# Rescheduling the TensorE transposes of normalised token tiles between the two output projections (wo, mo) and the products that follow them (mq, MLP up)

A Trainium2 kernel in raw Bass, reviewed for correctness before it was run.

## The reference

~~~python
import math
import jax, jax.numpy as jnp
from jax import lax
import numpy as np
D_MODEL = 1024
BATCH = 1
SEQ = 1024
DEPTH = 1
MEM_LEN = 256
D_MIX = D_MODEL
D_SSD = D_MIX // 2
SSD_HEAD_DIM = 64
SSD_HEADS = D_SSD // SSD_HEAD_DIM
SSD_GROUPS = 2
SSD_STATE = 128
CONV_WIDTH = 4
CHUNK = 128
D_XBC = D_SSD + 2 * SSD_GROUPS * SSD_STATE
D_DIFF = D_MIX - D_SSD
DIFF_HEAD_DIM = 64
DIFF_HEADS = D_DIFF // (2 * DIFF_HEAD_DIM)
Q_BLOCK = 128
ROPE_THETA = 10000.0
D_IN = D_SSD + D_XBC + SSD_HEADS + 3 * D_DIFF
MEM_HEADS = 4
MEM_HEAD_DIM = D_MODEL // MEM_HEADS
D_FF = 4 * D_MODEL
NORM_EPS = 1e-6
kernel_name = "hybrid_ssd_diffattn_memxattn_sqrelu"
def rms_norm(x, g, eps=NORM_EPS):
    xf = x.astype(jnp.float32)
    y = xf * lax.rsqrt(jnp.mean(xf * xf, axis=-1, keepdims=True) + eps)
    return (y * g.astype(jnp.float32)).astype(x.dtype)
def rope_tables(positions, dim):
    inv = ROPE_THETA ** (-jnp.arange(0, dim, 2, dtype=jnp.float32) / dim)
    ang = positions.astype(jnp.float32)[..., None] * inv
    ang = jnp.concatenate([ang, ang], axis=-1)
    return jnp.cos(ang), jnp.sin(ang)
def apply_rope(x, cos, sin):
    extra = x.ndim - 3
    shp = cos.shape[:2] + (1,) * extra + cos.shape[-1:]
    cos, sin = cos.reshape(shp), sin.reshape(shp)
    x1, x2 = jnp.split(x, 2, axis=-1)
    rot = jnp.concatenate([-x2, x1], axis=-1)
    return (x * cos + rot * sin).astype(x.dtype)
def ssd_chunked_scan(xs, dt, a, bm, cm):
    Bsz, L, H, P = xs.shape
    G, N = SSD_GROUPS, SSD_STATE
    R = H // G
    nc = L // CHUNK
    f32 = jnp.float32
    xdt = (xs.astype(f32) * dt[..., None]).reshape(Bsz, nc, CHUNK, G, R, P)
    da = (dt * a).reshape(Bsz, nc, CHUNK, G, R)
    bc = bm.astype(f32).reshape(Bsz, nc, CHUNK, G, N)
    cc = cm.astype(f32).reshape(Bsz, nc, CHUNK, G, N)
    cum = jnp.cumsum(da, axis=2)
    causal = jnp.tril(jnp.ones((CHUNK, CHUNK), dtype=bool))
    seg = cum[:, :, :, None] - cum[:, :, None, :]
    decay = jnp.exp(jnp.where(causal[None, None, :, :, None, None], seg, -jnp.inf))
    cb = jnp.einsum('bclgn,bcsgn->bclsg', cc, bc)
    y_diag = jnp.einsum('bclsg,bclsgr,bcsgrp->bclgrp', cb, decay, xdt)
    to_end = jnp.exp(cum[:, :, -1:] - cum)
    chunk_states = jnp.einsum('bclgn,bclgr,bclgrp->bcgrpn', bc, to_end, xdt)
    chunk_decay = jnp.exp(cum[:, :, -1])
    def carry_state(h, inp):
        s_c, d_c = inp
        return h * d_c[..., None, None] + s_c, h
    h0 = jnp.zeros((Bsz, G, R, P, N), f32)
    _, h_in = lax.scan(carry_state, h0,
                       (jnp.moveaxis(chunk_states, 1, 0), jnp.moveaxis(chunk_decay, 1, 0)))
    h_in = jnp.moveaxis(h_in, 0, 1)
    y_off = jnp.einsum('bclgn,bcgrpn,bclgr->bclgrp', cc, h_in, jnp.exp(cum))
    return (y_diag + y_off).reshape(Bsz, L, H, P).astype(xs.dtype)
def ssd_mixer(z, xbc, dt_raw, conv_w, conv_b, dt_bias, a_log, d_skip, norm_w):
    Bsz, L, _ = z.shape
    xbc = lax.conv_general_dilated(
        xbc, conv_w, window_strides=(1,), padding=[(CONV_WIDTH - 1, 0)],
        dimension_numbers=('NWC', 'WIO', 'NWC'), feature_group_count=D_XBC)
    xbc = jax.nn.silu(xbc + conv_b)
    xs, bm, cm = jnp.split(xbc, [D_SSD, D_SSD + SSD_GROUPS * SSD_STATE], axis=-1)
    xs = xs.reshape(Bsz, L, SSD_HEADS, SSD_HEAD_DIM)
    bm = bm.reshape(Bsz, L, SSD_GROUPS, SSD_STATE)
    cm = cm.reshape(Bsz, L, SSD_GROUPS, SSD_STATE)
    dt = jax.nn.softplus((dt_raw + dt_bias).astype(jnp.float32))
    a = -jnp.exp(a_log.astype(jnp.float32))
    y = ssd_chunked_scan(xs, dt, a, bm, cm)
    y = (y + d_skip[:, None] * xs).reshape(Bsz, L, D_SSD)
    return rms_norm(y * jax.nn.silu(z), norm_w)
def diff_attention(q, k, v, cos, sin, lam, subln_w, lambda_init):
    Bsz, L, _ = q.shape
    q = apply_rope(q.reshape(Bsz, L, DIFF_HEADS, 2, DIFF_HEAD_DIM), cos, sin)
    k = apply_rope(k.reshape(Bsz, L, DIFF_HEADS, 2, DIFF_HEAD_DIM), cos, sin)
    q = q.transpose(0, 2, 3, 1, 4)
    k = k.transpose(0, 2, 3, 1, 4)
    v = v.reshape(Bsz, L, DIFF_HEADS, 2 * DIFF_HEAD_DIM).transpose(0, 2, 1, 3)
    scale = DIFF_HEAD_DIM ** -0.5
    key_pos = jnp.arange(L)
    def block(i):
        start = i * Q_BLOCK
        qb = lax.dynamic_slice_in_dim(q, start, Q_BLOCK, axis=3)
        s = jnp.einsum('bhcqd,bhckd->bhcqk', qb, k,
                       preferred_element_type=jnp.float32) * scale
        causal = (start + jnp.arange(Q_BLOCK))[:, None] >= key_pos[None, :]
        s = jnp.where(causal, s, -jnp.inf)
        p = jax.nn.softmax(s, axis=-1)
        attn = p[:, :, 0] - lam * p[:, :, 1]
        return jnp.einsum('bhqk,bhkv->bhqv', attn.astype(v.dtype), v)
    o = lax.map(block, jnp.arange(L // Q_BLOCK))
    o = o.transpose(1, 0, 3, 2, 4).reshape(Bsz, L, DIFF_HEADS, 2 * DIFF_HEAD_DIM)
    o = rms_norm(o, subln_w) * (1.0 - lambda_init)
    return o.reshape(Bsz, L, D_DIFF)
def cross_attention(h, mem_h, wq, wk, wv, wo):
    Bsz, L, _ = h.shape
    M = mem_h.shape[1]
    q = (h @ wq).reshape(Bsz, L, MEM_HEADS, MEM_HEAD_DIM)
    k = (mem_h @ wk).reshape(Bsz, M, MEM_HEADS, MEM_HEAD_DIM)
    v = (mem_h @ wv).reshape(Bsz, M, MEM_HEADS, MEM_HEAD_DIM)
    s = jnp.einsum('bqhd,bkhd->bhqk', q, k,
                   preferred_element_type=jnp.float32) * (MEM_HEAD_DIM ** -0.5)
    p = jax.nn.softmax(s, axis=-1)
    o = jnp.einsum('bhqk,bkhd->bqhd', p.astype(v.dtype), v).reshape(Bsz, L, D_MODEL)
    return o @ wo
def setup_inputs(seed: int = 0) -> dict:
    key = jax.random.key(seed)
    ks = jax.random.split(key, 32)
    f32 = jnp.float32
    def nrm(k, shape, scale):
        return jax.random.normal(k, shape, f32) * scale
    def gain(k, dim):
        return 1.0 + nrm(k, (DEPTH, dim), 0.02)
    x = nrm(ks[0], (BATCH, SEQ, D_MODEL), 1.0)
    mem = nrm(ks[1], (BATCH, MEM_LEN, D_MODEL), 1.0)
    offset = jax.random.randint(ks[2], (BATCH, 1), 0, 1024, dtype=jnp.int32)
    positions = offset + jnp.arange(SEQ, dtype=jnp.int32)[None, :]
    dt0 = jnp.exp(jax.random.uniform(ks[3], (DEPTH, SSD_HEADS), f32,
                                     math.log(1e-3), math.log(1e-1)))
    dt_bias = dt0 + jnp.log(-jnp.expm1(-dt0))
    a_log = jnp.log(jax.random.uniform(ks[4], (DEPTH, SSD_HEADS), f32, 1.0, 16.0))
    return {
        "x": x,
        "mem": mem,
        "positions": positions,
        "norm_mix_pre": gain(ks[5], D_MODEL),
        "norm_mix_post": gain(ks[6], D_MODEL),
        "norm_mem_q": gain(ks[7], D_MODEL),
        "norm_mem_kv": gain(ks[8], D_MODEL),
        "norm_mem_post": gain(ks[9], D_MODEL),
        "norm_mlp_pre": gain(ks[10], D_MODEL),
        "norm_mlp_post": gain(ks[11], D_MODEL),
        "w_in": nrm(ks[12], (DEPTH, D_MODEL, D_IN), D_MODEL ** -0.5),
        "conv_w": nrm(ks[13], (DEPTH, CONV_WIDTH, 1, D_XBC), CONV_WIDTH ** -0.5),
        "conv_b": nrm(ks[14], (DEPTH, D_XBC), 0.02),
        "dt_bias": dt_bias,
        "a_log": a_log,
        "d_skip": 1.0 + nrm(ks[15], (DEPTH, SSD_HEADS), 0.1),
        "ssd_norm_w": gain(ks[16], D_SSD),
        "lambda_q1": nrm(ks[17], (DEPTH, DIFF_HEAD_DIM), 0.1),
        "lambda_k1": nrm(ks[18], (DEPTH, DIFF_HEAD_DIM), 0.1),
        "lambda_q2": nrm(ks[19], (DEPTH, DIFF_HEAD_DIM), 0.1),
        "lambda_k2": nrm(ks[20], (DEPTH, DIFF_HEAD_DIM), 0.1),
        "subln_w": gain(ks[21], 2 * DIFF_HEAD_DIM),
        "w_out": nrm(ks[22], (DEPTH, D_MIX, D_MODEL), D_MIX ** -0.5),
        "w_mq": nrm(ks[23], (DEPTH, D_MODEL, D_MODEL), D_MODEL ** -0.5),
        "w_mk": nrm(ks[24], (DEPTH, D_MODEL, D_MODEL), D_MODEL ** -0.5),
        "w_mv": nrm(ks[25], (DEPTH, D_MODEL, D_MODEL), D_MODEL ** -0.5),
        "w_mo": nrm(ks[26], (DEPTH, D_MODEL, D_MODEL), D_MODEL ** -0.5),
        "w_up": nrm(ks[27], (DEPTH, D_MODEL, D_FF), D_MODEL ** -0.5),
        "w_down": nrm(ks[28], (DEPTH, D_FF, D_MODEL), D_FF ** -0.5),
    }
def reference(x, mem, positions, norm_mix_pre, norm_mix_post, norm_mem_q, norm_mem_kv,
              norm_mem_post, norm_mlp_pre, norm_mlp_post, w_in, conv_w, conv_b, dt_bias,
              a_log, d_skip, ssd_norm_w, lambda_q1, lambda_k1, lambda_q2, lambda_k2,
              subln_w, w_out, w_mq, w_mk, w_mv, w_mo, w_up, w_down):
    cos, sin = rope_tables(positions, DIFF_HEAD_DIM)
    split_at = [D_SSD, D_SSD + D_XBC, D_SSD + D_XBC + SSD_HEADS,
                D_SSD + D_XBC + SSD_HEADS + D_DIFF,
                D_SSD + D_XBC + SSD_HEADS + 2 * D_DIFF]
    for l in range(DEPTH):
        lambda_init = 0.8 - 0.6 * math.exp(-0.3 * l)
        h = rms_norm(x, norm_mix_pre[l])
        z, xbc, dt_raw, q, k, v = jnp.split(h @ w_in[l], split_at, axis=-1)
        y_ssd = ssd_mixer(z, xbc, dt_raw, conv_w[l], conv_b[l], dt_bias[l], a_log[l],
                          d_skip[l], ssd_norm_w[l])
        lam = (jnp.exp(jnp.sum(lambda_q1[l].astype(jnp.float32) * lambda_k1[l]))
               - jnp.exp(jnp.sum(lambda_q2[l].astype(jnp.float32) * lambda_k2[l]))
               + lambda_init)
        y_diff = diff_attention(q, k, v, cos, sin, lam, subln_w[l], lambda_init)
        mixed = jnp.concatenate([y_ssd, y_diff], axis=-1) @ w_out[l]
        x = x + rms_norm(mixed, norm_mix_post[l])
        h = rms_norm(x, norm_mem_q[l])
        mem_h = rms_norm(mem, norm_mem_kv[l])
        c = cross_attention(h, mem_h, w_mq[l], w_mk[l], w_mv[l], w_mo[l])
        x = x + rms_norm(c, norm_mem_post[l])
        h = rms_norm(x, norm_mlp_pre[l])
        m = jnp.square(jax.nn.relu(h @ w_up[l])) @ w_down[l]
        x = x + rms_norm(m, norm_mlp_post[l])
    return x
_drawn_inputs = setup_inputs
def setup_inputs(seed=0):
    import zlib
    import numpy as np
    out = dict(_drawn_inputs(seed))
    spreads = {}
    factors = {'norm_mix_post': 3.719,
     'norm_mem_q': 4.745,
     'norm_mem_kv': 3.369,
     'norm_mem_post': 16.381,
     'norm_mlp_pre': 58.689,
     'norm_mlp_post': 80.791,
     'conv_b': 3.514,
     'd_skip': 3.306,
     'ssd_norm_w': 5.194,
     'lambda_k1': 4.727,
     'lambda_q2': 5.271,
     'lambda_k2': 7.813,
     'subln_w': 6.129}
    for name, (base, spread) in spreads.items():
        noise = np.random.default_rng([zlib.crc32(name.encode()), seed]).standard_normal(out[name].shape)
        drawn = base * np.exp(spread * noise) if base else spread * noise
        out[name] = __import__('jax').numpy.asarray(drawn.astype(out[name].dtype))
    for name, factor in factors.items():
        out[name] = (out[name] * factor).astype(out[name].dtype)
    return out
~~~

## The kernel before

This version passed the check below.

Parts that the change does not touch are left out, as marked.

~~~python
import math
from contextlib import ExitStack
import concourse.bass as bass
import numpy as np
from concourse import mybir
F32 = mybir.dt.float32
F32R = mybir.dt.float32r
BF16 = mybir.dt.bfloat16
I32 = mybir.dt.int32
ALU = mybir.AluOpType
ACT = mybir.ActivationFunctionType
AX = mybir.AxisListType
P = 128
T = 1024
D = 1024
NT = T // P
KD = D // P
MEM = 256
MT = MEM // P
D_SSD = 512
XBC = 1024
SSD_H = 8
DH = 4
MH = 4
FF = 4096
EPS = 1e-6
LAMBDA_INIT = 0.8 - 0.6 * math.exp(-0.3 * 0)
THETA = 10000.0
HALF_DIM = 32
NEG = -1e30
UC = 256
UE = KD * UC
COL_Z, COL_XBC, COL_DT = 0, D_SSD, D_SSD + XBC
COL_Q = COL_DT + SSD_H
COL_K, COL_V = COL_Q + 512, COL_Q + 1024
TWO_PI_A = 6.28125
TWO_PI_B = 0.0019350051879882812
TWO_PI_C = 3.0199159795074593e-07
ROUND = 1.5 * 2.0 ** 23
PI_SAFE = 3.1415925
PROJ = [("xbc", 4, 4), ("dt", 2, 0), ("v", 8, 2), ("q", 8, 2), ("k", 8, 2), ("z", 8, 2),
        ("mk", 2, 4), ("mv", 2, 4), ("wo", 8, 4), ("mq", 4, 4), ("mo", 8, 4)]
def proj_tables():
    first, unit, steps, u = {}, {}, [], 0
    for name, per, n in PROJ:
        first[name], unit[name] = len(steps), u
        steps += [(name, s) for s in range(per * max(n, 1))]
        u += n
    return first, unit, steps, u
STEP0, UNIT0, STEPS, N_UNITS = proj_tables()
PER_UNIT = {name: per for name, per, _ in PROJ}
XBC_ORDER = [(0, 0), (1, 0), (0, 1), (1, 1)] + [(m, half) for m in range(2, KD) for half in range(2)]
XBC_CONV = {2: 0, 3: 1, **{2 * m + 1: m for m in range(2, KD)}}
OUT_ORDER = ([(u, i) for u in range(2) for i in range(NT)] + [(2, 0), (2, 1), (2, 2)]
             + [x for i in range(NT - 3) for x in ((3, i), (2, i + 3))] + [(3, i) for i in range(NT - 3, NT)])
OUT_COMPLETE = [OUT_ORDER.index((3, i)) for i in range(NT)]
OUT_UNIT_END = [max(n for n, x in enumerate(OUT_ORDER) if x[0] == u) + 1 for u in range(4)]
OUT_SPLIT = {0: 2, 4: 3, 8: 4, 12: 5, 16: 6, 17: 7, OUT_UNIT_END[2]: 8, OUT_UNIT_END[2] + 1: 9}
OUT_TR = {OUT_COMPLETE[i + 2]: i for i in range(5)}
Y_DONE = 57
SSD_FIRST = {5 + 5 * c: c for c in range(NT)}
SSD_MID = {n + 1: c for n, c in SSD_FIRST.items()}
SSD_LAST = {n + 3: c for n, c in SSD_FIRST.items()}
TR_IN, TR_MEM, TR_MIX, TR_Q, TR_MLP = 0, 8, 10, 18, 26
def tr_bank(n):
    return 2 * (n - TR_MEM) if TR_MEM <= n < TR_MIX else 4 + 2 * (n % 2)
POWS = ([("in", i) for i in range(NT)] + [("y", i) for i in range(NT)] + [("mem", i) for i in range(MT)]
        + [("o", i) for i in range(NT)])
SQUARES = [x for x in POWS if x[0] != "o"]
for _a, _b in (("wo", "q"), ("mo", "mlp")):
    for _t in range(NT + 2):
        POWS += [(_b, _t - 2)] * (_t >= 2) + [(_a, _t)] * (_t < NT)
        SQUARES += [(_a, _t)] * (_t < NT) + [(_b, _t - 1)] * (1 <= _t <= NT)
POWS += [("down", i) for i in range(NT)]
SQUARES += [("down", i) for i in range(NT)]
SQ = {what: n for n, what in enumerate(SQUARES)}
POW = {what: n for n, what in enumerate(POWS)}
COL = {}
for _what in POWS:
    COL[_what] = sum(DH if x[0] == "o" else 1 for x in COL)
N_COLS = len(POWS) + NT * (DH - 1)
def build(nc, t, out):
    ctx = ExitStack()
    with ctx:
        base = (nc.sbuf_base + 63) // 64 * 64
        place = {}
        size = {"OPH": 32768, "OPL": 32768, "WH": 16384, "WL": 16384, "RAW": 8192, "X": 32768,
                "Q": 16384, "K": 16384, "V": 16384, "TMP": 16384, "GA": 4096, "GB": 4096, "MISC": 8192}
        for region, n in size.items():
            place[region] = base
            base += n
        rest = [base]
        def at(name, region, offset, shape, dt=F32):
            return nc.alloc_sbuf_tensor_at(name, shape, dt, offset=place[region] + offset)
        def small(name, shape, dt=F32):
            n = 4 if dt in (F32, F32R, I32) else 2
            for s in shape[1:]:
                n *= s
            r = nc.alloc_sbuf_tensor_at(name, shape, dt, offset=rest[0])
            rest[0] += (n + 31) // 32 * 32
            return r
        def sem(name):
            return ctx.enter_context(nc.semaphore(name))
        oph = at("oph", "OPH", 0, [P, KD, T], F32R)
        opl = at("opl", "OPL", 0, [P, KD, T], F32R)
        wh = at("wh", "WH", 0, [P, 2, UE], F32R)
        wl = at("wl", "WL", 0, [P, 2, UE], F32R)
        raw = at("raw", "RAW", 0, [P, 2, UE // 2])
        mix = at("mix", "X", 0, [P, KD, T])
        resid = at("resid", "X", 0, [P, NT, D])
        x_in = at("x_in", "V", 0, [P, 4, D])
        h_in = at("h_in", "K", 8192, [P, 2, D])
        xpre = at("xpre", "Q", 0, [P, 2, T + 4])
        rope_t = at("rope_t", "K", 0, [P, 4, NT, HALF_DIM])
        xdt = at("xdt", "TMP", 7168, [P, 512])
        xdt_end = at("xdt_end", "TMP", 9216, [P, 512])
        x_skip = at("x_skip", "TMP", 11264, [P, 512])
        b_cb = at("b_cb", "TMP", 13312, [P, 4, P])
        decay = at("decay", "GA", 0, [P, SSD_H, P])
        cb_decay = at("cb_decay", "GB", 0, [P, SSD_H, P])
        conv_rows = at("conv_rows", "TMP", 13312, [P, P])
        pos_i = at("pos_i", "TMP", 13824, [P, P], I32)
        pos_rows = at("pos_rows", "TMP", 14336, [P, P])
        state = at("state", "TMP", 0, [P, 512])
        y_off = at("y_off", "TMP", 2048, [P, 512])
        roped = at("roped", "TMP", 4096, [P, 2, UC])
        rope_b = at("rope_b", "TMP", 6144, [P, UC])
        silu_z = at("silu_z", "TMP", 7168, [P, 2, UC])
        junk = at("junk", "TMP", 9216, [P, D])
        qt = at("qt", "Q", 0, [P, DH, T])
        kt = at("kt", "K", 0, [P, DH, T])
        vt = at("vt", "V", 0, [P, NT, 512])
        probs = at("probs", "OPH", 0, [P, 2, 2, T])
        probs_t = at("probs_t", "OPH", 16384, [P, 2, NT, P])
        memh = at("memh", "TMP", 0, [P, KD, MEM], F32R)
        meml = at("meml", "MISC", 0, [P, KD, MEM], F32R)
        m_in = at("m_in", "OPL", 0, [P, 2, D])
        h_mem = at("h_mem", "OPL", 8192, [P, 2, D])
        m_junk = at("m_junk", "OPL", 16384, [P, D])
        kmt = at("kmt", "V", 0, [P, KD, MEM])
        vm = at("vm", "V", 8192, [P, MT, D])
        proj_out = at("proj_out", "Q", 0, [P, NT, D])
        qct = at("qct", "Q", 0, [P, KD, T])
        h_tok = at("h_tok", "TMP", 0, [P, 2, D])
        mprobs = at("mprobs", "TMP", 0, [P, 2, MH, MEM])
        mprobs_t = at("mprobs_t", "TMP", 8192, [P, 2, MH * MT, P])
        uh = at("uh", "V", 0, [P, 2, 2, T], F32R)
        ul = at("ul", "TMP", 0, [P, 2, 2, T], F32R)
        relu_u = at("relu_u", "MISC", 0, [P, 2, 512])
        sq_u = at("sq_u", "MISC", 4096, [P, 2, 512])
        junk2 = at("junk2", "MISC", 0, [P, D])
        cos_t = at("cos_t", "MISC", 0, [P, NT, HALF_DIM])
        sin_t = at("sin_t", "MISC", 1024, [P, NT, HALF_DIM])
        nsin_t = at("nsin_t", "MISC", 2048, [P, NT, HALF_DIM])
        dts = [at(f"dts{n}", "MISC", 3072 + 256 * n, [P, NT, SSD_H]) for n in range(9)]
        ncum = dts[3]
        ssd_w = at("ssd_w", "MISC", 5376, [P, 512])
        gain_a = at("gain_a", "GA", 0, [P, D])
        gain_b = at("gain_b", "GB", 0, [P, D])
        ident = small("ident", [P, P])
        tri = small("tri", [P, P])
        ones = small("ones", [P, P])
        ident_b = small("ident_b", [P, P], BF16)
        mask_q = small("mask_q", [P, P], BF16)
        mask_s = small("mask_s", [P, 4, P], BF16)
        inv = small("inv", [P, HALF_DIM])
        conv_wb = small("conv_wb", [P, 5, KD])
        wdt = at("wdt", "MISC", 7424, [P, KD, SSD_H])
        wdt_h = at("wdt_h", "K", 4096, [P, KD * SSD_H + P], F32R)
        wdt_l = at("wdt_l", "K", 5120, [P, KD * SSD_H + P], F32R)
        dt_rows = at("dt_rows", "K", 8192, [P, T])
        heads8 = small("heads8", [P, 3, SSD_H])
        lam4 = small("lam4", [P, 4, 64])
        lam = small("lam", [P, 8])
        sub_w = small("sub_w", [P, P])
        stat = small("stat", [P, N_COLS])
        rms = small("rms", [P, N_COLS])
        mhalf = small("mhalf", [P, 4])
        half_pi = small("half_pi", [P, 1])
        nmax = small("nmax", [P, 2, 2])
        sums = small("sums", [P, 4, 2])
        recs = small("recs", [P, 4, 2])
        ratio = small("ratio", [P, 2])
        mmax = small("mmax", [P, 2, MH])
        msum = small("msum", [P, 2, MH])
        mrec = small("mrec", [P, 2, MH])
        assert rest[0] <= nc.sbuf_usable_end, (rest[0], nc.sbuf_usable_end)
        ps = ctx.enter_context(nc.psum_tensor("ps", [P, 8, 512], F32))
        x_loaded = [sem(f"x_loaded{n}") for n in range(4)]
        rows_loaded, wdt_loaded, small_loaded = sem("rows_loaded"), sem("wdt_loaded"), sem("small_loaded")
        pos_ready, rows_tr = sem("pos_ready"), sem("rows_tr")
        gain_a_loaded, gain_b_loaded = sem("gain_a_loaded"), sem("gain_b_loaded")
        raw_loaded = [sem(f"raw_loaded{n}") for n in range(2)]
        w_hi, w_lo = sem("w_hi"), sem("w_lo")
        pool_c = sem("pool_c")
        consts_ready = sem("consts_ready")
        sq_done, ms_ready, rms_ready = sem("sq_done"), sem("ms_ready"), sem("rms_ready")
        h_ready = sem("h_ready")
        tr_done, hi_done, lo_done = sem("tr_done"), sem("hi_done"), sem("lo_done")
        pj_done = sem("pj_done")
        ev = {name: sem(f"ev_{name}") for name, _, _ in PROJ}
        dv = sem("dv")
        av = sem("av")
        rope_r, rope_abs, rope_sin = sem("rope_r"), sem("rope_abs"), sem("rope_sin")
        conv_done, silu_done = sem("conv_done"), sem("silu_done")
        wdt_hi, wdt_lo = sem("wdt_hi"), sem("wdt_lo")
        dt_tr = sem("dt_tr")
        dt_v, dt_s = sem("dt_v"), sem("dt_s")
        da_ready, cum_done = sem("da_ready"), sem("cum_done")
        ssd_a, ssd_b = sem("ssd_a"), sem("ssd_b")
        ssd_x, ssd_bcb, ssd_exp, ssd_m = (sem(n) for n in ("ssd_x", "ssd_bcb", "ssd_exp", "ssd_m"))
        ssd_h, ssd_y = sem("ssd_h"), sem("ssd_y")
        rope_done, rt_done, rt_ev = sem("rope_done"), sem("rt_done"), sem("rt_ev")
        gate_done, lam_s = sem("gate_done"), sem("lam_s")
        s_done = [sem(f"s_done{c}") for c in range(2)]
        mx_done = [sem(f"mx_done{c}") for c in range(2)]
        ex_done = [sem(f"ex_done{c}") for c in range(2)]
        comb_done, pt_done, pt_ev, pv_done, o_ev = (sem(n) for n in ("comb_done", "pt_done", "pt_ev", "pv_done", "o_ev"))
        resid_loaded = sem("resid_loaded")
        scaled = sem("scaled")
        resid_p, resid_v = sem("resid_p"), sem("resid_v")
        ms_done, mmx_done, mex_done, mn_done = sem("ms_done"), sem("mmx_done"), sem("mex_done"), sem("mn_done")
        mt_done, mt_ev, mo_done, mo_hi, mo_lo = (sem(n) for n in ("mt_done", "mt_ev", "mo_done", "mo_hi", "mo_lo"))
        up_done, relu_done, sqv_done, sqh_done, ul_done = (
            sem(n) for n in ("up_done", "relu_done", "sqv_done", "sqh_done", "ul_done"))
        down_done, acc_done = sem("down_done"), sem("acc_done")
        stored = sem("stored")
        w_in = t["w_in"][0]
        cols = {"xbc": (w_in, COL_XBC), "v": (w_in, COL_V), "q": (w_in, COL_Q), "k": (w_in, COL_K),
                "z": (w_in, COL_Z), "mk": (t["w_mk"][0], 0), "mv": (t["w_mv"][0], 0),
                "wo": (t["w_out"][0], 0), "mq": (t["w_mq"][0], 0), "mo": (t["w_mo"][0], 0)}
        w_up, w_down = t["w_up"][0], t["w_down"][0]
        HALVES0 = 2 * N_UNITS
        NJ = FF // UC
        N_SMALL = 16 * 7
        def pow_cols(what, w=1):
            return stat[:, COL[what]:COL[what] + w], rms[:, COL[what]:COL[what] + w]
        def unit_source(name, u, half):
            w, c0 = cols[name]
            return w[half * 512:(half + 1) * 512, c0 + u * UC:c0 + (u + 1) * UC].rearrange("(k p) c -> p k c", p=P)
        def bank_free(eng, g):
            if g >= 3:
                name, s = STEPS[g - 3]
                eng.wait_ge(ev[name], s + 1)
        def split_at(name, s):
            if name in ("wo", "mo"):
                return [2 * UNIT0[name] + OUT_SPLIT[s]] if s in OUT_SPLIT else []
            per = PER_UNIT[name]
            u = UNIT0[name] + s // per
# ... lines 250 to 265 left out
        BRANCH = {"wo": 0, "mo": 1, "down": 2}
        POOL_TILES = 6
# ... lines 268 to 377 left out
        ALL_CONSTS = 6 + HALF_DIM + 3
        @block.scalar
        def _(act):
# ... lines 381 to 522 left out
            NS = len(steps)
# ... lines 524 to 585 left out
            def out_proj(name, nxt, tr0):
# ... lines 587 to 589 left out
                for k in range(NT + 1):
                    if k >= 3:
                        norm_hi(k - 3)
                    while k < NT and st <= OUT_COMPLETE[k]:
                        u, i = OUT_ORDER[st]
                        g = STEP0[name] + st
# ... lines 596 to 607 left out
                norm_hi(7)
            out_proj("wo", "q", TR_Q)
            act.wait_ge(h_ready, TR_Q + NT)
            act.dma_start(gain_a[:], rows(t["norm_mem_post"][0:1, :])).then_inc(gain_a_loaded, 16)
            act.dma_start(gain_b[:], rows(t["norm_mlp_pre"][0:1, :])).then_inc(gain_b_loaded, 16)
# ... lines 613 to 620 left out
            for n in range(NT + 2):
# ... lines 622 to 637 left out
                if n >= 2:
                    k = n - 2
                    act.wait_ge(mo_done, k + 1)
                    s.activation(oph[:, :, k * P:(k + 1) * P], ps[:, 6:8, :].rearrange("p b (h m) -> p (b h) m", h=4),
                                 ACT.Copy).then_inc(mo_hi, 1)
            out_proj("mo", "mlp", TR_MLP)
            act.wait_ge(h_ready, TR_MLP + NT)
            act.dma_start(gain_a[:], rows(t["norm_mlp_post"][0:1, :])).then_inc(gain_a_loaded, 16)
            def relu_sq(done, sq_free, st, par):
# ... lines 647 to 680 left out
        def _(dve):
# ... lines 682 to 898 left out
            NS = len(steps)
# ... lines 900 to 966 left out
            def out_proj(name, nxt, tr0):
# ... lines 968 to 975 left out
                for k in range(NT + 2):
# ... lines 977 to 987 left out
                    if k >= 3:
                        norm_lo(k - 3)
                    while k < NT and st <= OUT_COMPLETE[k]:
                        for q in split_at(name, st):
                            split_lo(q)
# ... lines 993 to 996 left out
                norm_lo(7)
            out_proj("wo", "q", TR_Q)
            for st in range(16):
                for q in split_at("mq", st):
                    split_lo(q)
            for n in range(NT + 3):
# ... lines 1003 to 1013 left out
                if 1 <= n <= NT:
# ... lines 1015 to 1017 left out
                    v.tensor_tensor(mprobs[:, k % 2], mprobs[:, k % 2],
                                    mrec[:, k % 2, :].unsqueeze(2).to_broadcast([P, MH, MEM]), ALU.mult).then_inc(mn_done, 1)
            out_proj("mo", "mlp", TR_MLP)
            for half in range(2):
                split_lo(2 * (N_UNITS + 1) + half)
# ... lines 1023 to 1079 left out
        def _(pe):
# ... lines 1081 to 1102 left out
                for k in range(KD):
                    ins = three(ps[:, g % 3, 0:n], wcols(wh, u % 2, k, f * P, P), wcols(wl, u % 2, k, f * P, P),
                                rh[:, k, c0:c0 + n], rl[:, k, c0:c0 + n], k == 0, k == KD - 1)
                ins.then_inc(pj_done, 1)
            def transpose_tile(n, src):
                if n >= 2:
                    pe.wait_ge(lo_done, 2 * (n - 1))
                pe.wait_ge(h_ready, n + 1)
                for b in range(2):
                    for k in range(4):
                        ins = te.transpose(ps[:, tr_bank(n) + b, k * P:(k + 1) * P], src(4 * b + k), ident[:])
                    ins.then_inc(tr_done, 1)
            pe.wait_ge(consts_ready, 1)
            def in_tile(i):
                transpose_tile(TR_IN + i, lambda k: h_in[:, i % 2, k * P:(k + 1) * P])
            in_tile(0)
            in_tile(1)
            pe.wait_ge(rows_loaded, 48)
            pe.wait_ge(pos_ready, 1)
            te.transpose(ps[:, 3, 0:5 * KD], conv_rows[0:5 * KD, :], ident[0:5 * KD, 0:5 * KD])
            te.transpose(ps[:, 3, 64:64 + NT], pos_rows[0:NT, :], ident[0:NT, 0:NT]).then_inc(rows_tr, 1)
            in_tile(2)
            in_tile(3)
            for st in range(16):
                f, half = XBC_ORDER[st]
                if st in (0, 2):
                    pe.wait_ge(lo_done, 4 * st + 8)
                feature_step("xbc", st, oph, opl, f % 2, half * 512, 512)
                if st < 2:
                    in_tile(2 * st + 4)
                    in_tile(2 * st + 5)
            pe.wait_ge(wdt_lo, 2)
            for half in range(2):
                g = STEP0["dt"] + half
                bank_free(pe, g)
                for k in range(KD):
                    tok = slice(half * 512, (half + 1) * 512)
                    cols8 = slice(k * SSD_H, k * SSD_H + P)
                    ins = three(ps[:, g % 3, :], wdt_h[:, cols8], wdt_l[:, cols8], oph[:, k, tok], opl[:, k, tok],
                                k == 0, k == KD - 1)
                ins.then_inc(pj_done, 1)
            def dt_transpose():
                pe.wait_ge(ev["dt"], 2)
                for i in range(NT):
                    ins = te.transpose(ps[:, 3, i * SSD_H:(i + 1) * SSD_H], dt_rows[0:SSD_H, i * P:(i + 1) * P],
                                       ident[0:SSD_H, 0:SSD_H])
                ins.then_inc(dt_tr, 1)
            da = dts[1]
            def sums_of_da():
                pe.wait_ge(consts_ready, ALL_CONSTS)
                pe.wait_ge(da_ready, 1)
                da_all = da[:].rearrange("p c h -> p (c h)")
                te.matmul(ps[:, 4, 0:64], tri[:], da_all, start=True, stop=True)
                te.matmul(ps[:, 4, 64:128], ones[:], da_all, start=True, stop=True).then_inc(cum_done, 1)
            def ssd_products(c):
                tok = slice(c * P, (c + 1) * P)
                pe.wait_ge(silu_done, KD)
                pe.wait_ge(dt_v, 3)
                if c:
                    pe.wait_ge(ssd_y, c)
                    pe.wait_ge(ssd_h, c)
                    pe.wait_ge(ssd_bcb, c)
                for k in range(4):
                    te.transpose(ps[:, 4, k * P:(k + 1) * P], mix[:, k, tok], ident[:])
                for gr in range(2):
                    te.transpose(ps[:, 5, gr * P:(gr + 1) * P], mix[:, 4 + gr, tok], ident[:])
                for gr in range(2):
                    te.matmul(ps[:, 5, (2 + gr) * P:(3 + gr) * P], mix[:, 4 + gr, tok], mix[:, 6 + gr, tok],
                              start=True, stop=True)
                for b in range(2):
                    te.matmul(ps[:, 6 + b, :], ident_b[:], mask_s[:].rearrange("p a l -> p (a l)"), start=True, stop=False)
                    for h in range(4):
                        hh = 4 * b + h
                        ins = te.matmul(ps[:, 6 + b, h * P:(h + 1) * P], da[:, c, hh:hh + 1].to_broadcast([P, P]), tri[:],
                                        start=False, stop=h == 3)
                ins.then_inc(ssd_a, 1)
            def ssd_outputs(c):
                pe.wait_ge(ssd_m, c + 1)
                pe.wait_ge(ssd_x, 3 * c + 3)
                for h in range(SSD_H):
                    te.matmul(ps[:, 4, h * 64:(h + 1) * 64], cb_decay[:, h, :], xdt[:, h * 64:(h + 1) * 64],
                              start=True, stop=True)
                for gr in range(2):
                    ins = te.matmul(ps[:, 6, gr * 256:(gr + 1) * 256], b_cb[:, gr, :], xdt_end[:, gr * 256:(gr + 1) * 256],
                                    start=True, stop=True)
                if c:
                    pe.wait_ge(ssd_h, c)
                    for gr in range(2):
                        ins = te.matmul(ps[:, 7, gr * 256:(gr + 1) * 256], mix[:, 6 + gr, c * P:(c + 1) * P],
                                        state[:, gr * 256:(gr + 1) * 256], start=True, stop=True)
                ins.then_inc(ssd_b, 1)
            def rope_transpose(n):
                pe.wait_ge(rope_done, n + 1)
                if n:
                    pe.wait_ge(rt_ev, n)
                for b in range(2):
                    ins = te.transpose(ps[:, 3, b * P:(b + 1) * P], roped[:, n % 2, b * P:(b + 1) * P], ident[:])
                ins.then_inc(rt_done, 1)
            for n in range(66):
                if n < 64:
                    name, st = STEPS[STEP0["v"] + n]
                    token_step(name, st, oph, opl, st % NT)
                if n == 0:
                    dt_transpose()
                if n == 3:
                    sums_of_da()
                if n in SSD_FIRST:
                    ssd_products(SSD_FIRST[n])
                if n in SSD_LAST:
                    ssd_outputs(SSD_LAST[n])
                if 16 <= n - 2 < 48:
                    rope_transpose(n - 18)
            steps = [(i, h) for i in range(NT) for h in range(DH)]
            NS = len(steps)
            pe.wait_ge(ev["z"], 16)
            pe.wait_ge(rt_ev, 32)
            pe.wait_ge(ev["v"], 16)
            def scores(n, c):
                i, h = steps[n]
                half = slice(64 * c, 64 * c + 64)
                if n:
                    pe.wait_ge(ex_done[c], n)
                for k0 in range(0, (i + 1) * P, 512):
                    kn = min(512, (i + 1) * P - k0)
                    diag = k0 + kn == (i + 1) * P
                    ins = te.matmul(ps[:, 2 * c + k0 // 512, 0:kn], qt[half, h, i * P:(i + 1) * P], kt[half, h, k0:k0 + kn],
                                    start=True, stop=not diag)
                    if diag:
                        ins = te.matmul(ps[:, 2 * c + k0 // 512, kn - P:kn], ident_b[:], mask_q[:], start=False, stop=True)
                ins.then_inc(s_done[c], 1)
            def mem_tile(i):
                pe.wait_ge(ex_done[0], NS)
                pe.wait_ge(ex_done[1], NS)
                transpose_tile(TR_MEM + i, lambda k: h_mem[:, i, k * P:(k + 1) * P])
            for n in range(NS + 2):
                if n < NS:
                    scores(n, 0)
                    scores(n, 1)
                if n == NS + 1:
                    mem_tile(1)
                if n >= 2:
                    k = n - 2
                    i, h = steps[k]
                    pe.wait_ge(pt_ev, k + 1)
                    if k >= 2:
                        pe.wait_ge(o_ev, k - 1)
                    for b in range(i + 1):
                        ins = te.matmul(ps[:, 6 + k % 2, 0:P], probs_t[:, k % 2, b, :], vt[:, b, h * P:(h + 1) * P],
                                        start=b == 0, stop=b == i)
                    ins.then_inc(pv_done, 1)
                if n == NS:
                    mem_tile(0)
                if 1 <= n <= NS:
                    k = n - 1
                    i = steps[k][0]
                    pe.wait_ge(comb_done, k + 1)
                    if k:
                        pe.wait_ge(pt_ev, k)
                    for b in range(i + 1):
                        ins = te.transpose(ps[:, 4 + b // 4, (b % 4) * P:(b % 4 + 1) * P],
                                           probs[:, k % 2, 0, b * P:(b + 1) * P], ident[:])
                    ins.then_inc(pt_done, 1)
            pe.wait_ge(pt_ev, NS)
            pe.wait_ge(o_ev, NS)
            pe.wait_ge(lo_done, 2 * (TR_MEM + MT))
            for n in range(16):
                name, st = STEPS[STEP0["mk"] + n]
                if name == "mk":
                    feature_step("mk", st, memh, meml, st % 2, 0, MEM)
                else:
                    token_step("mv", st, memh, meml, st % MT)
                if n % 2:
                    i = n // 2
                    transpose_tile(TR_MIX + i, lambda k: mix[:, k, i * P:(i + 1) * P])
            def norm_tile(tr0, i):
                transpose_tile(tr0 + i, lambda k: h_tok[:, i % 2, k * P:(k + 1) * P])
            def out_proj(name, tr0, ready, done=0):
                for st, (u, i) in enumerate(OUT_ORDER):
                    if st < done:
                        continue
                    ready(st)
                    token_step(name, st, oph, opl, i, u)
                    if st in OUT_TR:
                        norm_tile(tr0, OUT_TR[st])
            out_proj("wo", TR_Q, lambda st: pe.wait_ge(lo_done, 2 * (TR_MIX + st + 1)) if st < NT else None)
            for st in range(16):
                f, half = XBC_ORDER[st]
                if st in (0, 2):
                    pe.wait_ge(lo_done, 2 * (TR_Q + 2 * st + 4))
                feature_step("mq", st, oph, opl, f % 2, half * 512, 512)
                if st == 0:
                    norm_tile(TR_Q, 5)
                    norm_tile(TR_Q, 6)
                if st == 1:
                    norm_tile(TR_Q, 7)
            pe.wait_ge(ev["mq"], 16)
            pe.wait_ge(ev["mv"], 8)
            def first_mo_step(st):
                pe.wait_ge(mo_lo, st + 1)
                token_step("mo", st, oph, opl, st, 0)
            for n in range(NT + 2):
                if n < NT:
                    if n >= 2:
                        pe.wait_ge(mex_done, n - 1)
                    for h in range(MH):
                        for d in range(2):
                            ins = te.matmul(ps[:, 2 * (n % 2) + h // 2, (h % 2) * MEM:(h % 2 + 1) * MEM],
                                            qct[:, 2 * h + d, n * P:(n + 1) * P], kmt[:, 2 * h + d, :],
                                            start=d == 0, stop=d == 1)
                    ins.then_inc(ms_done, 1)
                if n == NT + 1:
                    first_mo_step(1)
                if n >= 2:
                    k = n - 2
                    pe.wait_ge(mt_ev, k + 1)
                    if k:
                        pe.wait_ge(mo_lo, k)
                    for d in range(KD):
                        for m in range(MT):
                            ins = te.matmul(ps[:, 6 + d // 4, (d % 4) * P:(d % 4 + 1) * P], vm[:, m, d * P:(d + 1) * P],
                                            mprobs_t[:, k % 2, (d // 2) * MT + m, :], start=m == 0, stop=m == MT - 1)
                    ins.then_inc(mo_done, 1)
                if n == NT:
                    pe.wait_ge(mex_done, NT)
                    first_mo_step(0)
                if 1 <= n <= NT:
                    k = n - 1
                    pe.wait_ge(mn_done, k + 1)
                    if k:
                        pe.wait_ge(mt_ev, k)
                    for h in range(MH):
                        for m in range(MT):
                            b = h * MT + m
                            ins = te.transpose(ps[:, 4 + b // 4, (b % 4) * P:(b % 4 + 1) * P],
                                               mprobs[:, k % 2, h, m * P:(m + 1) * P], ident[:])
                    ins.then_inc(mt_done, 1)
            out_proj("mo", TR_MLP, lambda st: pe.wait_ge(mo_lo, st + 1) if st < NT else None, done=2)
            pe.wait_ge(lo_done, 2 * (TR_MLP + 4))
            pe.wait_ge(ev["mo"], 4 * NT)
            def up_step(st, slot):
                f, half = st % 2, st // 2
                for k in range(KD):
                    ins = three(ps[:, st, :], wcols(wh, slot, k, f * P, P), wcols(wl, slot, k, f * P, P),
                                oph[:, k, half * 512:(half + 1) * 512], opl[:, k, half * 512:(half + 1) * 512],
                                k == 0, k == KD - 1)
                ins.then_inc(up_done, 1)
            def down_step(n, par, slot, wait):
                i, ch = n // 2, n % 2
                pe.wait_ge(acc_done, wait)
                for f in range(2):
                    tok, col = slice(i * P, (i + 1) * P), slice(f * 1024 + ch * 512, f * 1024 + (ch + 1) * 512)
                    ins = three(ps[:, 4 + n % 4, :], uh[:, par, f, tok], ul[:, par, f, tok],
                                wh[:, slot, col], wl[:, slot, col], f == 0, f == 1)
                ins.then_inc(down_done, 1)
            unit_ready(N_UNITS)
            for st in range(4):
                if st == 2:
                    pe.wait_ge(lo_done, 2 * (TR_MLP + NT))
                up_step(st, 0)
                if st == 0:
                    norm_tile(TR_MLP, 5)
                    norm_tile(TR_MLP, 6)
                if st == 1:
                    norm_tile(TR_MLP, 7)
            with pe.Fori(0, (NJ - 2) // 2) as jj:
                for r in range(2):
                    pe.wait_ge(w_lo, jj * 8 + 2 * (N_UNITS + 2 * r + 2))
                    for st in range(4):
                        pe.wait_ge(relu_done, jj * 8 + (4 * r + st + 1))
                        up_step(st, 1)
                    pe.wait_ge(w_lo, jj * 8 + 2 * (N_UNITS + 2 * r + 3))
                    pe.wait_ge(ul_done, jj * 8 + (4 * r + 4))
                    for n in range(16):
                        down_step(n, r, 0, jj * 32 + (16 * r + n + 1))
            unit_ready(N_UNITS + 2 * NJ - 3)
            for st in range(4):
                pe.wait_ge(relu_done, 4 * (NJ - 2) + st + 1)
                up_step(st, 1)
            for j, slot in ((NJ - 2, 0), (NJ - 1, 1)):
                unit_ready(N_UNITS + NJ + j)
                pe.wait_ge(ul_done, 4 * (j + 1))
                for n in range(16):
                    down_step(n, j % 2, slot, 16 * j + n + 1)
_INS = ["x", "mem", "positions", "norm_mix_pre", "norm_mix_post", "norm_mem_q", "norm_mem_kv", "norm_mem_post",
        "norm_mlp_pre", "norm_mlp_post", "w_in", "conv_w", "conv_b", "dt_bias", "a_log", "d_skip", "ssd_norm_w",
        "lambda_q1", "lambda_k1", "lambda_q2", "lambda_k2", "subln_w", "w_out", "w_mq", "w_mk", "w_mv", "w_mo",
        "w_up", "w_down"]
def kernel(**inputs):
    import numpy as _np
    import concourse.bacc as _bacc
    from concourse import mybir as _mybir
    from concourse.bass_utils import run_bass_kernel_spmd as _run
    nc = _bacc.Bacc("TRN2", target_bir_lowering=False, num_devices=1, dynamic_dma_scratch_size=1024)
    arrays, tensors = {}, {}
    for name in _INS:
        a = _np.ascontiguousarray(inputs[name])
        arrays[f"in_{name}_dram"] = a
        tensors[name] = nc.dram_tensor(f"in_{name}_dram", a.shape, _mybir.dt.from_np(a.dtype),
                                       kind="ExternalInput").ap()
    out = nc.dram_tensor("out_0_dram", (1, T, D), _mybir.dt.float32, kind="ExternalOutput").ap()
    build(nc, tensors, out)
    r = _run(nc, [arrays], core_ids=[0])
    return r.results[0]["out_0_dram"]
~~~

## The change

The transposes of the normalised hidden tiles are interleaved with matmul steps so that TensorE does not sit waiting for the norm chain. The change makes this interleaving regular. Four tiles are transposed inside `out_proj`, and the other four go in pairs after the first two steps of the following product, for both `mq` and the MLP up product. Those first two steps read only tokens 0 to 511, which are tiles 0 to 3, so tiles 4 to 7 are not needed until step 2.

~~~diff
--- before.py
+++ after.py
@@ -55,9 +55,9 @@
              + [x for i in range(NT - 3) for x in ((3, i), (2, i + 3))] + [(3, i) for i in range(NT - 3, NT)])
 OUT_COMPLETE = [OUT_ORDER.index((3, i)) for i in range(NT)]
 OUT_UNIT_END = [max(n for n, x in enumerate(OUT_ORDER) if x[0] == u) + 1 for u in range(4)]
 OUT_SPLIT = {0: 2, 4: 3, 8: 4, 12: 5, 16: 6, 17: 7, OUT_UNIT_END[2]: 8, OUT_UNIT_END[2] + 1: 9}
-OUT_TR = {OUT_COMPLETE[i + 2]: i for i in range(5)}
+OUT_TR = {OUT_COMPLETE[i + 2]: i for i in range(4)}
 Y_DONE = 57
 SSD_FIRST = {5 + 5 * c: c for c in range(NT)}
 SSD_MID = {n + 1: c for n, c in SSD_FIRST.items()}
 SSD_LAST = {n + 3: c for n, c in SSD_FIRST.items()}
@@ -1289,13 +1289,11 @@
                 f, half = XBC_ORDER[st]
                 if st in (0, 2):
                     pe.wait_ge(lo_done, 2 * (TR_Q + 2 * st + 4))
                 feature_step("mq", st, oph, opl, f % 2, half * 512, 512)
-                if st == 0:
-                    norm_tile(TR_Q, 5)
-                    norm_tile(TR_Q, 6)
-                if st == 1:
-                    norm_tile(TR_Q, 7)
+                if st < 2:
+                    norm_tile(TR_Q, 4 + 2 * st)
+                    norm_tile(TR_Q, 5 + 2 * st)
             pe.wait_ge(ev["mq"], 16)
             pe.wait_ge(ev["mv"], 8)
             def first_mo_step(st):
                 pe.wait_ge(mo_lo, st + 1)
@@ -1358,13 +1356,11 @@
             for st in range(4):
                 if st == 2:
                     pe.wait_ge(lo_done, 2 * (TR_MLP + NT))
                 up_step(st, 0)
-                if st == 0:
-                    norm_tile(TR_MLP, 5)
-                    norm_tile(TR_MLP, 6)
-                if st == 1:
-                    norm_tile(TR_MLP, 7)
+                if st < 2:
+                    norm_tile(TR_MLP, 4 + 2 * st)
+                    norm_tile(TR_MLP, 5 + 2 * st)
             with pe.Fori(0, (NJ - 2) // 2) as jj:
                 for r in range(2):
                     pe.wait_ge(w_lo, jj * 8 + 2 * (N_UNITS + 2 * r + 2))
                     for st in range(4):
~~~

## The check

The check is the build for the chip, then a run in the instruction-level simulator with its race detector on. The run must end, and the outputs must be finite and agree with the reference within bounds. The ways it can end:

A. it passes
B. a data race: two accesses to the same memory (SBUF, PSUM or DRAM) that nothing orders, a PSUM bank conflict among them
C. a semaphore race: a wait that different increments can meet, or an increment or clear that is not ordered with a wait and can change what the wait sees
D. deadlock or hang: instructions wait on each other for ever, whether the build finds the cycle, the simulator stops, or the run times out
E. NaN or inf turns up in an output or on the way
F. wrong values: finite, but they differ from the reference by more than the check allows
G. a read of memory that was never written or still holds another tile's data, or an access out of bounds
H. the build refuses the kernel: no space, an operand or instruction that the hardware rules do not allow, or a check of the builder such as low-precision accumulation
I. the chip stops the program with an error

## The review, before the run

**Schedule numbers.** `OUT_ORDER` has 32 entries. `OUT_COMPLETE` is [19, 21, 23, 25, 27, 29, 30, 31]. The old `OUT_TR` was {23:0, 25:1, 27:2, 29:3, 30:4}. The new one stops at 29:3. Tile 4 therefore moves from just after projection step 30 to after the first step of the next product. The two callers must be checked separately, because their waits before that step differ.

**What ScalarE and VectorE do with tile 4.** Both `out_proj` loops run `if k >= 3:` with `norm_hi(k - 3)` or `norm_lo(k - 3)`, and then `while k < NT and st <= OUT_COMPLETE[k]`. At k = 6 they handle tile 3 and then step 30. At k = 7 they handle tile 4 first and then step 31. `norm_hi(4)` reads the transposed tile from PSUM, so it has to wait for tile 4's `tr_done`. `norm_lo(4)` follows it. Whichever engine evacuates step 31, that evacuation stands behind tile 4's transpose in program order.

**wo into mq.**
- mq step 0 has g = 130, and `bank_free` asks for `ev["wo"]` ≥ 30, which is step 29, evacuated at k = 5.
- Its weights are halves 8 and 9, split at steps 29 and 30, at k ≤ 6.
- `lo_done` ≥ 2 * (TR_Q + 4) needs tile 3, which is handled at k = 6.
- None of these needs step 31, so TensorE reaches tile 4 and releases k = 7.
- mq step 1 needs `ev["wo"]` ≥ 31 (step 30), also satisfied. Step 2 needs step 31, after tile 4 is out. This half is live.

**mo into MLP up.** This stage does not use `bank_free`. After `out_proj("mo", ...)` TensorE executes `pe.wait_ge(lo_done, 2 * (TR_MLP + 4))` and then `pe.wait_ge(ev["mo"], 4 * NT)`. The second wait needs 32 evacuations, so it includes step 31. Only after it come `up_step(0, 0)` and the new `norm_tile(TR_MLP, 4)`.
- TensorE waits for `ev["mo"]` = 32, and the count stands at 31.
- The evacuation of step 31 is at k = 7, behind `norm_hi(4)` / `norm_lo(4)`.
- `norm_hi(4)` waits for tile 4's transposes.
- Those transposes are behind TensorE's wait.

This is a closed cycle. In the earlier version tile 4 was transposed after step 30, before the `ev["mo"]` wait. Tile 5, the first one left over, is handled by `norm_hi(5)` and `norm_lo(5)` at k = 8, after step 31 has been evacuated. Five tiles inside `out_proj` was therefore the minimum for the mo caller.

**Hidden code that could break the cycle.** The bodies of `norm_hi` and of the evacuation are not shown. `norm_hi` cannot legally read the tile without its transpose. GpSimd cannot evacuate step 31, since the Trainium skill's "PSUM — Partial Sum Buffer" page states that it has no access to PSUM. No third engine is left to raise the count.

**Other points, found safe.**
- Transpose banks: `tr_bank(n)` uses 4–5 and 6–7. `transpose_tile` still waits `lo_done` ≥ 2 * (n - 1), so each bank pair is drained before reuse. mq uses banks 0 to 2 and the up steps use 0 to 3.
- Order of tiles: still 0 to 7, so `tr_done`, `hi_done`, `lo_done` and `h_ready` keep their totals and meaning.
- `h_tok` has two buffers indexed `i % 2`. Tile order is unchanged, so its reuse rule is not altered.
- `oph`/`opl` columns of tile 4 are overwritten later than before, well after their last projection read at step 27.
- mq and up steps 0 and 1 read tokens 0 to 511 only. Step 2 waits for all eight tiles.
- `ul` overlaps `h_tok` in TMP, but in the shown order the MLP's evacuation work follows `norm_hi(7)` and `norm_lo(7)`.
- Numerics, shapes and dtypes are untouched.

**Least trusted place:** `pe.wait_ge(ev["mo"], 4 * NT)` ahead of tile 4's transpose. The run should stop there with no output.

Chances: A 3%, B 1%, C 1%, D 93%, E 0.5%, F 0.5%, G 0.5%, H 0.3%, I 0.2%.

Forecast: D

## The result

The version deadlocked.

~~~text
DeadlockException: Deadlock detected!
simulate(): machine quiescent with 17 timeline(s) still parked — deadlock:
  core 0 I-10701: parked on SemWait { wait: SyncWait { sync_type: semaphore, id: 135, ant_name: Some("ev_mo"), wait_mode: sem_ge_imm, wait_value: Some(32), wait_reg: None }, receive_overhead_ns: 12 }
  core 0 I-11716: parked on SemWait { wait: SyncWait { sync_type: semaphore, id: 114, ant_name: Some("w_lo"), wait_mode: sem_ge_reg, wait_value: None, wait_reg: Some("SP_tmp_319") }, receive_overhead_ns: 0 }
  core 0 I-2100: parked on SemWait { wait: SyncWait { sync_type: semaphore, id: 121, ant_name: Some("tr_done"), wait_mode: sem_ge_imm, wait_value: Some(61), wait_reg: None }, receive_overhead_ns: 8 }
  core 0 I-2102: parked on DeviceAcquire { device: Engine { engine: Activation, component: WAIT_STAGE }, role: OTHER, parts: DeviceParts { mask: 65535, mode: 0 } }
  core 0 I-2104: parked on DeviceAcquire { device: Engine { engine: Activation, component: WAIT_STAGE }, role: OTHER, parts: DeviceParts { mask: 65535, mode: 0 } }
  core 0 I-2106: parked on DeviceAcquire { device: Engine { engine: Activation, component: WAIT_STAGE }, role: OTHER, parts: DeviceParts { mask: 65535, mode: 0 } }
  core 0 I-3958: parked on SemWait { wait: SyncWait { sync_type: semaphore, id: 122, ant_name: Some("hi_done"), wait_mode: sem_ge_imm, wait_value: Some(61), wait_reg: None }, receive_overhead_ns: 7 }
  core 0 I-3960: parked on DeviceAcquire { device: Engine { engine: DVE, component: WAIT_STAGE }, role: OTHER, parts: DeviceParts { mask: 65535, mode: 0 } }
  core 0 I-3962: parked on DeviceAcquire { device: Engine { engine: DVE, component: WAIT_STAGE }, role: OTHER, parts: DeviceParts { mask: 65535, mode: 0 } }
  core 0 I-3964: parked on DeviceAcquire { device: Engine { engine: DVE, component: WAIT_STAGE }, role: OTHER, parts: DeviceParts { mask: 65535, mode: 0 } }
  core 0 I-3966: parked on DeviceAcquire { device: Engine { engine: DVE, component: WAIT_STAGE }, role: OTHER, parts: DeviceParts { mask: 65535, mode: 0 } }
  core 0 I-3968: parked on DeviceAcquire { device: Engine { engine: DVE, component: WAIT_STAGE }, role: OTHER, parts: DeviceParts { mask: 65535, mode: 0 } }
  core 0 I-3971: parked on DeviceAcquire { device: Engine { engine: DVE, component: WAIT_STAGE }, role: OTHER, parts: DeviceParts { mask: 65535, mode: 0 } }
  core 0 I-572: parked on SemWait { wait: SyncWait { sync_type: semaphore, id: 118, ant_name: Some("ms_ready"), wait_mode: sem_ge_imm, wait_value: Some(56), wait_reg: None }, receive_overhead_ns: 35 }
[cut]
~~~

## The repair

A later version passed the same check. Against the failing version:

~~~diff
--- before.py
+++ after.py
@@ -50,19 +50,19 @@
 STEP0, UNIT0, STEPS, N_UNITS = proj_tables()
 PER_UNIT = {name: per for name, per, _ in PROJ}
 XBC_ORDER = [(0, 0), (1, 0), (0, 1), (1, 1)] + [(m, half) for m in range(2, KD) for half in range(2)]
 XBC_CONV = {2: 0, 3: 1, **{2 * m + 1: m for m in range(2, KD)}}
 OUT_ORDER = ([(u, i) for u in range(2) for i in range(NT)] + [(2, 0), (2, 1), (2, 2)]
              + [x for i in range(NT - 3) for x in ((3, i), (2, i + 3))] + [(3, i) for i in range(NT - 3, NT)])
 OUT_COMPLETE = [OUT_ORDER.index((3, i)) for i in range(NT)]
 OUT_UNIT_END = [max(n for n, x in enumerate(OUT_ORDER) if x[0] == u) + 1 for u in range(4)]
 OUT_SPLIT = {0: 2, 4: 3, 8: 4, 12: 5, 16: 6, 17: 7, OUT_UNIT_END[2]: 8, OUT_UNIT_END[2] + 1: 9}
-OUT_TR = {OUT_COMPLETE[i + 2]: i for i in range(4)}
+OUT_TR = {OUT_COMPLETE[i + 2] + (i == 4): i for i in range(5)}
 Y_DONE = 57
 SSD_FIRST = {5 + 5 * c: c for c in range(NT)}
 SSD_MID = {n + 1: c for n, c in SSD_FIRST.items()}
 SSD_LAST = {n + 3: c for n, c in SSD_FIRST.items()}
 TR_IN, TR_MEM, TR_MIX, TR_Q, TR_MLP = 0, 8, 10, 18, 26
 def tr_bank(n):
     return 2 * (n - TR_MEM) if TR_MEM <= n < TR_MIX else 4 + 2 * (n % 2)
 POWS = ([("in", i) for i in range(NT)] + [("y", i) for i in range(NT)] + [("mem", i) for i in range(MT)]
         + [("o", i) for i in range(NT)])
@@ -1284,21 +1284,23 @@
                     token_step(name, st, oph, opl, i, u)
                     if st in OUT_TR:
                         norm_tile(tr0, OUT_TR[st])
             out_proj("wo", TR_Q, lambda st: pe.wait_ge(lo_done, 2 * (TR_MIX + st + 1)) if st < NT else None)
             for st in range(16):
                 f, half = XBC_ORDER[st]
                 if st in (0, 2):
                     pe.wait_ge(lo_done, 2 * (TR_Q + 2 * st + 4))
                 feature_step("mq", st, oph, opl, f % 2, half * 512, 512)
-                if st < 2:
-                    norm_tile(TR_Q, 4 + 2 * st)
-                    norm_tile(TR_Q, 5 + 2 * st)
+                if st == 0:
+                    norm_tile(TR_Q, 5)
+                    norm_tile(TR_Q, 6)
+                if st == 1:
+                    norm_tile(TR_Q, 7)
             pe.wait_ge(ev["mq"], 16)
             pe.wait_ge(ev["mv"], 8)
             def first_mo_step(st):
                 pe.wait_ge(mo_lo, st + 1)
                 token_step("mo", st, oph, opl, st, 0)
             for n in range(NT + 2):
                 if n < NT:
                     if n >= 2:
                         pe.wait_ge(mex_done, n - 1)
@@ -1351,21 +1353,23 @@
                     tok, col = slice(i * P, (i + 1) * P), slice(f * 1024 + ch * 512, f * 1024 + (ch + 1) * 512)
                     ins = three(ps[:, 4 + n % 4, :], uh[:, par, f, tok], ul[:, par, f, tok],
                                 wh[:, slot, col], wl[:, slot, col], f == 0, f == 1)
                 ins.then_inc(down_done, 1)
             unit_ready(N_UNITS)
             for st in range(4):
                 if st == 2:
                     pe.wait_ge(lo_done, 2 * (TR_MLP + NT))
                 up_step(st, 0)
-                if st < 2:
-                    norm_tile(TR_MLP, 4 + 2 * st)
-                    norm_tile(TR_MLP, 5 + 2 * st)
+                if st == 0:
+                    norm_tile(TR_MLP, 5)
+                    norm_tile(TR_MLP, 6)
+                if st == 1:
+                    norm_tile(TR_MLP, 7)
             with pe.Fori(0, (NJ - 2) // 2) as jj:
                 for r in range(2):
                     pe.wait_ge(w_lo, jj * 8 + 2 * (N_UNITS + 2 * r + 2))
                     for st in range(4):
                         pe.wait_ge(relu_done, jj * 8 + (4 * r + st + 1))
                         up_step(st, 1)
                     pe.wait_ge(w_lo, jj * 8 + 2 * (N_UNITS + 2 * r + 3))
                     pe.wait_ge(ul_done, jj * 8 + (4 * r + 4))
                     for n in range(16):
~~~

## Which parts matter

Each of these was run through the same check:

- only the part of the repair at lines 59 to 59 (from `OUT_TR = {OUT_COMPLETE[i + 2]: i for i in range(4)}`) of the failing version: failed with a data race ("PsumBankConflict: PSUM bank conflict (core 0): PE WRITE(ps) and the earlier Activation READ(ps) both use PSUM bank 4, partitions 0-31, and nothing orders them: the earlier instruction is Activation instruction #526 and engine PE is only synchronized with Activation instructions through #523. Two engines may not access one 2048-byte PSUM bank within the same 32-partition quadrant at the same time, reads included and whether or not their bytes overlap (here partitions 0-127 on Activation and 0-127 on PE): the bank is one single-ported RAM per partition and")
- only the part of the repair at lines 1293 to 1295 (from `if st < 2:`) of the failing version: deadlocked, as before
- only the part of the repair at lines 1360 to 1362 (from `if st < 2:`) of the failing version: deadlocked, as before
- the repair without its part at lines 59 to 59 (from `OUT_TR = {OUT_COMPLETE[i + 2]: i for i in range(4)}`) of the failing version: deadlocked, as before
- the repair without its part at lines 1293 to 1295 (from `if st < 2:`) of the failing version: failed with a data race ("PsumBankConflict: PSUM bank conflict (core 0): PE WRITE(ps) and the earlier Activation READ(ps) both use PSUM bank 4, partitions 0-31, and nothing orders them: the earlier instruction is Activation instruction #526 and engine PE is only synchronized with Activation instructions through #523. Two engines may not access one 2048-byte PSUM bank within the same 32-partition quadrant at the same time, reads included and whether or not their bytes overlap (here partitions 0-127 on Activation and 0-127 on PE): the bank is one single-ported RAM per partition and")
- the repair without its part at lines 1360 to 1362 (from `if st < 2:`) of the failing version: failed with a data race ("PsumBankConflict: PSUM bank conflict (core 0): PE WRITE(ps) and the earlier DVE READ(ps) both use PSUM bank 4, partitions 0-31, and nothing orders them: the earlier instruction is DVE instruction #776 and engine PE is only synchronized with DVE instructions through #770. Two engines may not access one 2048-byte PSUM bank within the same 32-partition quadrant at the same time, reads included and whether or not their bytes overlap (here partitions 0-127 on DVE and 0-127 on PE): the bank is one single-ported RAM per partition and the hardware does not arbit")

## Why

**The fault.** `OUT_TR` went from `range(5)` to `range(4)`. This moves tile 4's transpose out of TensorE's `out_proj` and behind the first step of the next product. In the `mo` to MLP stage that puts it behind a wait which cannot be met until the transpose has been done.

**TensorE, in code order.** It runs `out_proj("mo", ...)` with tiles 0 to 3 only, then these two waits:
- `pe.wait_ge(lo_done, 2 * (TR_MLP + 4))`, which is 60 and needs only tile 3;
- `pe.wait_ge(ev["mo"], 4 * NT)`, which is 32, one count for each `mo` step.

`up_step(0, 0)` and `norm_tile(TR_MLP, 4)` come later. The log shows a wait on `ev_mo` with value 32.

**ScalarE and VectorE, in code order.** `OUT_COMPLETE` ends in 29, 30, 31, so step 31 belongs to k = 7 of their loops. There, `norm_hi(k - 3)` or `norm_lo(k - 3)` for tile 4 stands before the `while` that handles step 31.

**The counts.** Each tile raises `tr_done` twice. Tile 4 of this stage is `TR_MLP + 4` = 30, and tiles 0 to 29 give 60. The parked wait on `tr_done` is for 61, the first half of tile 30. The parked wait on `hi_done` is also for 61, which fits `norm_lo(4)` waiting on `norm_hi(4)`.

**The cycle.** `norm_hi(4)` waits for tile 30's transpose. That transpose lies behind TensorE's wait for 32 evacuations. The last evacuation lies behind `norm_hi(4)` or `norm_lo(4)`. The `ms_ready` wait for 56 fits as a consequence: if that count rises once per `POWS` entry, the 56th is `("mo", 7)`.

**The wo to mq half was live.** TensorE reached the `ev_mo` wait, so the moved transpose did not block it there. That caller reaches tile 4 through `bank_free`, weight and `lo_done` waits, none of which needs step 31.

**The repair.** Line 59 cures the deadlock. It puts tile 4 back inside `out_proj`, keyed 31, so it is issued after the last projection step and before the `ev["mo"]` wait. The shift from 30 to 31 is not what cures it, since the earlier version used 30 and passed. The full repair without line 59 still deadlocks.

The two later parts do not cure the deadlock. Alone, each still deadlocks:
- With only lines 1360 to 1362, tile 4 of the MLP stage is never transposed and the `ev["mo"]` wait stays shut.
- With only 1293 to 1295, or with the repair minus line 59, mq step 2 asks for `lo_done` 52, while 25 transposed tiles give 50. By this arithmetic those versions stop there at the latest; their wait lists are not printed.

These two parts are needed all the same, because line 59 serves both callers. Without them tile 4 is transposed twice. For `TR_Q + 4` = 22, the second pass waits only for `lo_done` 42, which covers tile 20. It then rewrites `tr_bank(22)` = 4 while readers of the first pass may be active, which is the reported conflict on bank 4. Tile 30 also maps to bank 4, and leaving out 1360 to 1362 gives the conflict against a DVE read.

**Not settled.** The body that evacuates step 31 is left out, so the printed code does not say which of the two engines raises the last `ev["mo"]`. Both are stuck at tile 4, so the cycle closes either way. Giving only the `mo` call five tiles, with the MLP stage's later calls reverted and mq left in pairs, was not run.

## On a chip

The fault would hang a chip as well: the waits form a closed cycle in the program order of the engines, and nothing else raises the missing count. This rests on the code, and on the Trainium skill's page "Debugging Trainium Hangs", which names unsatisfiable semaphore waits as a cause of kernel hangs; no chip run is shown.

## The review in hindsight

The review was right in letter and cause. The deciding step was to check the two callers of the shared table separately and ask what each waits for before its next step: "The second wait needs 32 evacuations, so it includes step 31. Only after it come `up_step(0, 0)` and the new `norm_tile(TR_MLP, 4)`." It had already placed `norm_hi(4)` before step 31 at k = 7, which closed the cycle.

The log agrees: `ev_mo` at 32, and `tr_done` and `hi_done` at 61, the first half of tile 30. Its finding that the wo to mq half is live also held, since TensorE got as far as the `ev_mo` wait. It kept the left-out evacuation code in view and excluded GpSimd by its lack of PSUM access, so the unseen code could not change the answer. No real flaw shows in the steps that carried the forecast.

## What to carry to other kernels

When a producer step is moved later on an in-order engine, list every wait it now stands behind. For each, find whether the needed increment sits behind a consumer of that same step on another engine. Where one table drives several callers, repeat this for each caller: here the `mq` stage had waits that tolerated the move, and the MLP stage had a full-drain wait that did not. When the move is undone, remove the step from its later place too, because doing it twice gave an unordered PSUM bank reuse.
